# A change to a kernel

A Trainium2 kernel in raw Bass. Each change is traced through the code before it is run; then its result is given, and at the end why.

## The inputs

From the reference program:

~~~python
D_MODEL = 1024
BATCH = 1
SEQ = 1024
DEPTH = 1
DEC_BATCH = 8
DEC_SEQ = 1
PAST_LEN = 8192
PAGE_SIZE = 128
CONV_DIM = D_MODEL // 2
CONV_GROUPS = 8
CONV_WIDTH = 3
N_HEADS = 8
V_HEAD_DIM = (D_MODEL - CONV_DIM) // N_HEADS
QK_NOPE_DIM = 64
QK_ROPE_DIM = 32
Q_RANK = 384
KV_RANK = 256
MIX_DIM = CONV_DIM + N_HEADS * V_HEAD_DIM
IN_DIM = 3 * CONV_DIM + Q_RANK + KV_RANK + QK_ROPE_DIM
D_FF = -(-8 * D_MODEL // 768) * 256
ROPE_THETA = 10000.0
Q_BLOCK = 128
LN_EPS = 1e-5
RMS_EPS = 1e-6
ALPHA = (2 * DEPTH) ** 0.25
BETA = (8 * DEPTH) ** -0.25
SM_SCALE = (QK_NOPE_DIM + QK_ROPE_DIM) ** -0.5
NEG_INF = -1e30
kernel_name = 'hymba_conv_mla_deepnorm_adaln_step'
_drawn_inputs = setup_inputs
def setup_inputs(seed: int = 0) -> dict:
    key = jax.random.key(seed)
    ks = jax.random.split(key, 26)
    f32 = jnp.float32
    n_pages = PAST_LEN // PAGE_SIZE
    n_phys = (5 * DEC_BATCH * n_pages) // 4
    def nrm(k, shape, s):
        return jax.random.normal(k, shape, f32) * s
    page_table = jax.random.permutation(ks[5], n_phys)[:DEC_BATCH * n_pages].reshape(DEC_BATCH, n_pages).astype(jnp.int32)
    return {
        'x_prompt': nrm(ks[0], (BATCH, SEQ, D_MODEL), 1.0),
        'x_sample': nrm(ks[1], (DEC_BATCH, DEC_SEQ, D_MODEL), 1.0),
        'cache_latent': nrm(ks[2], (DEPTH, n_phys, PAGE_SIZE, KV_RANK), 1.0),
        'cache_k_rope': nrm(ks[3], (DEPTH, n_phys, PAGE_SIZE, QK_ROPE_DIM), 1.0),
        'state_conv': nrm(ks[4], (DEPTH, DEC_BATCH, CONV_WIDTH - 1, CONV_DIM), 1.0),
        'page_table': page_table,
        'c_prompt': nrm(ks[6], (BATCH, D_MODEL), 1.0),
        'c_sample': nrm(ks[7], (DEC_BATCH, D_MODEL), 1.0),
        'w_ada': nrm(ks[8], (DEPTH, D_MODEL, 6 * D_MODEL), 0.1 * D_MODEL ** -0.5),
        'b_ada': nrm(ks[9], (DEPTH, 6 * D_MODEL), 0.01),
        'w_in': nrm(ks[10], (DEPTH, D_MODEL, IN_DIM), D_MODEL ** -0.5),
        'conv_w': nrm(ks[11], (DEPTH, CONV_WIDTH, CONV_DIM), CONV_WIDTH ** -0.5),
        'g_q': 1.0 + nrm(ks[12], (DEPTH, Q_RANK), 0.02),
        'g_kv': 1.0 + nrm(ks[13], (DEPTH, KV_RANK), 0.02),
        'w_uq': nrm(ks[14], (DEPTH, Q_RANK, N_HEADS, QK_NOPE_DIM + QK_ROPE_DIM), Q_RANK ** -0.5),
        'w_uk': nrm(ks[15], (DEPTH, KV_RANK, N_HEADS, QK_NOPE_DIM), KV_RANK ** -0.5),
        'w_uv': nrm(ks[16], (DEPTH, KV_RANK, N_HEADS, V_HEAD_DIM), KV_RANK ** -0.5),
        'w_o': nrm(ks[17], (DEPTH, MIX_DIM, D_MODEL), BETA * MIX_DIM ** -0.5),
        'ln1_g': 1.0 + nrm(ks[18], (DEPTH, D_MODEL), 0.02),
        'ln1_b': nrm(ks[19], (DEPTH, D_MODEL), 0.01),
        'w_gate': nrm(ks[20], (DEPTH, D_MODEL, D_FF), D_MODEL ** -0.5),
        'w_up': nrm(ks[21], (DEPTH, D_MODEL, D_FF), D_MODEL ** -0.5),
        'w_down': nrm(ks[22], (DEPTH, D_FF, D_MODEL), BETA * D_FF ** -0.5),
        'ln2_g': 1.0 + nrm(ks[23], (DEPTH, D_MODEL), 0.02),
        'ln2_b': nrm(ks[24], (DEPTH, D_MODEL), 0.01),
    }
def setup_inputs(seed=0):
    import zlib
    import numpy as np
    out = dict(_drawn_inputs(seed))
    spreads = {}
    factors = {'cache_latent': 8.0,
     'cache_k_rope': 8.0,
     'g_q': 8.0,
     'g_kv': 2.703,
     'ln1_g': 2.79,
     'ln1_b': 5.432,
     'ln2_g': 2.904,
     'ln2_b': 5.696}
    for name, (base, spread) in spreads.items():
        noise = np.random.default_rng([zlib.crc32(name.encode()), seed]).standard_normal(out[name].shape)
        drawn = base * np.exp(spread * noise) if base else spread * noise
        out[name] = __import__('jax').numpy.asarray(drawn.astype(out[name].dtype))
    for name, factor in factors.items():
        out[name] = (out[name] * factor).astype(out[name].dtype)
    return out
~~~

## The kernel

This version passes the check below. Parts that the changes do not touch are left out, as marked.

~~~python
from contextlib import ExitStack
import concourse.bass as bass
from concourse import mybir
F32 = mybir.dt.float32
F32R = mybir.dt.float32r
I32 = mybir.dt.int32
U32 = mybir.dt.uint32
ALU = mybir.AluOpType
ACT = mybir.ActivationFunctionType
AX_X = mybir.AxisListType.X
P = 128
D = 1024
KD = D // P
SEQ = 1024
NS = 8
TT = SEQ + NS
CONV = 512
# ... lines 18 to 20 left out
QR, KVR = 384, 256
# ... lines 22 to 30 left out
CH = [(0, 384), (384, 384), (768, TT - 768)]
NEG = -1e30
class Order:
    def __init__(self, eng, sem, base=0):
        self.eng, self.sem, self.base, self.n = eng, sem, base, 0
# ... lines 36 to 39 left out
    def wait(self):
        self.eng.wait_ge(self.sem, self.base + self.n)
    def then(self, ins):
        self.mark(ins).wait()
def wait(eng, sem, value):
    if not isinstance(value, int) or value > 0:
        eng.wait_ge(sem, value)
class Core:
    def __init__(self, nc, ctx):
        self.nc, self.ctx = nc, ctx
        self.stage_sems = []
        self.ps = ctx.enter_context(nc.psum_tensor("ps", [P, 8, 512], F32))
        self.ident = self.sb("ident", [P, P])
        self.modT = self.sb("modT", [P, 6 * KD, NS + 1])
        self.attn_sT = self.sb("attn_sT", [P, KC, NS])
    def sb(self, name, shape, dt=F32):
        return self.ctx.enter_context(self.nc.sbuf_tensor(name, shape, dt))
# ... lines 57 to 59 left out
    def lasting_sem(self, name):
        return self.ctx.enter_context(self.nc.semaphore(name))
# ... lines 62 to 81 left out
def phase_sample(core, io, S):
    nc = core.nc
    with ExitStack() as scope:
        def sb(name, shape, dt=F32):
            return scope.enter_context(nc.sbuf_tensor(name, shape, dt))
        sem = core.sem
        ps, ident, modT = core.ps, core.ident, core.modT
        ring = sb("ring", [P, RING, TOK * KVR])
# ... lines 90 to 185 left out
        with nc.Block() as block:
# ... lines 187 to 221 left out
            def _(pool):
# ... lines 223 to 230 left out
                def join(s):
                    pool.wait_ge(e_out, s + 1)
                    pool.wait_ge(o_out, GPS * (s + 1))
                    acc = o_row[:, s % 2, 0:KVR + 1]
# ... lines 235 to 324 left out
            def _(pe):
# ... lines 326 to 415 left out
                def score(g):
# ... lines 417 to 421 left out
                    for half in range(2):
                        for a in TILES_AT:
                            rows = slice(32 * a, 32 * a + 32)
# ... lines 425 to 428 left out
                    for a in TILES_AT:
                        rows = slice(32 * a, 32 * a + 32)
# ... lines 431 to 623 left out
class DecodeJoin:
    def __init__(self, core, scope, S):
        self.core, self.lat_s, self.s_new, self.last_stored = core, S["lat_s"], S["s_new"], S["last_stored"]
        self.rows_in, self.top_out, self.e_out, self.normed, self.turned, self.oT_out, self.valued, self.done = (
            core.lasting_sem("join_" + n) for n in ("rows_in", "top", "e", "normed", "turned", "oT", "valued", "done"))
        self.order = core.lasting_sem("join_order")
        self.fetches = NS + 2 * H
    def make_room(self, over, w_uv):
        self.w_uv = w_uv
        self.rows, self.lat_rows, self.s_rows, self.m_all, self.m_top, self.e_all, self.fin, self.den, self.oT = over(
            ("o_rows", [NS * H, PARTS, OW], F32), ("lat_rows", [NS * H, KVR], F32), ("s_rows", [NS * H, 1], F32),
            ("m_all", [NS * H, PARTS + 1], F32), ("m_top", [NS * H, 1], F32), ("e_all", [NS * H, PARTS + 1], F32),
            ("o_fin", [NS * H, KVR + 1], F32), ("den", [NS * H, 1], F32), ("oT_s", [P, KV, NS, H], F32))
# ... lines 637 to 644 left out
        order = Order(dve, self.order)
# ... lines 646 to 661 left out
    def turn(self, pe, bank):
        pe.wait_ge(self.normed, 1)
        for k in range(KV):
            last = pe.transpose(self.core.ps[:, bank, k * 64:(k + 1) * 64], self.fin[:, k * P:(k + 1) * P],
                                self.core.ident[0:64, 0:64])
        last.then_inc(self.turned, 1)
# ... lines 668 to 684 left out
def phase_input(core, io, M):
# ... lines 686 to 690 left out
    with ExitStack() as scope:
        def sb(name, shape, dt=F32):
            return scope.enter_context(nc.sbuf_tensor(name, shape, dt))
# ... lines 694 to 721 left out
        projected, sq1, squared, mean, root, normed = (sem(n) for n in (
# ... lines 723 to 741 left out
        NC = 3 * KC
        cols = [(n // 3) * P + CONV * (0, 2, 1)[n % 3] for n in range(NC)]
# ... lines 744 to 762 left out
        with nc.Block() as block:
# ... lines 764 to 810 left out
            def _(pe):
# ... lines 812 to 819 left out
                def turn(t):
                    pe.wait_ge(normed, t + 1)
                    wait(pe, t_lo, t)
                    if t == 0:
                        pe.wait_ge(order_s, 2)
                        pe.wait_ge(us_order, 1)
                    for k in range(KQ):
                        pe.transpose(ps[:, TB, k * P:(k + 1) * P], cn[:, t % 2, k * P:(k + 1) * P], ident[:])
                    for k in range(KV):
                        pe.transpose(ps[:, TB + 1, k * P:(k + 1) * P], cn[:, t % 2, QR + k * P:QR + (k + 1) * P], ident[:])
                    pe.transpose(ps[0:ROPE, TB + 1, 256:384], cn[:, t % 2, QR + KVR:], ident[:]).then_inc(turned, 1)
# ... lines 831 to 844 left out
                def convolve(u):
                    n, c = u // 3, u % 3
                    t0, tn = CH[c]
# ... lines 848 to 885 left out
            def _(act):
# ... lines 887 to 910 left out
                for t in range(NT):
# ... lines 912 to 919 left out
                    act.activation(stat[:, t % 2, 4:6], stat[:, t % 2, 2:4], ACT.Sqrt).then_inc(root, 1)
# ... lines 921 to 930 left out
                for n in range(NC):
# ... lines 932 to 939 left out
                    if n % 3 == 0:
                        for c, (t0, tn) in enumerate(CH):
# ... lines 942 to 944 left out
                            act.activation(hy[:, t0:t0 + tn], ps[:, u % 6, 0:tn], ACT.Copy).then_inc(read, 1)
                    if n % 3 == 2:
                        for c, (t0, tn) in enumerate(CH):
                            v = 3 * (n // 3) + c
                            act.wait_ge(gated, v + 1)
                            act.activation(Mc[:, 0, n // 3, t0:t0 + tn], o32[:, v % 2, 0:tn], ACT.Copy).then_inc(o_hi, 1)
            @block.gpsimd
            def _(pool):
                for n in range(2 * NT):
# ... lines 954 to 956 left out
                    pool.tensor_tensor(at[:, 1], u32[:].rearrange("p (k n) -> p k n", n=P), at[:, 0].bitcast(F32), ALU.subtract).then_inc(u_lo, 1)
# ... lines 958 to 960 left out
            def _(dve):
                order = Order(dve, order_s)
                usorder = Order(dve, us_order)
                def modulate(t, h):
# ... lines 965 to 972 left out
                    dve.tensor_tensor(at, at, shift, ALU.add).then_inc(x_32, 1)
                def low_w(k):
                    dve.wait_ge(wn_hi, k + 1)
                    dve.tensor_tensor(w_nat[1][:, k], wn_raw(k), w_nat[0][:, k].bitcast(F32), ALU.subtract).then_inc(wn_lo, 1)
                def lo(t):
# ... lines 978 to 984 left out
                    dve.tensor_tensor(krT[ROPE * 2:ROPE * 3, 1, tok], ps[0:ROPE, TB + 1, 256:384],
                                      krT[ROPE * 2:ROPE * 3, 0, tok].bitcast(F32), ALU.subtract).then_inc(t_lo, 1)
                def split_lo(j):
# ... lines 988 to 990 left out
                    dve.tensor_tensor(at[:, 1], raw[:, f], at[:, 0].bitcast(F32), ALU.subtract).then_inc(wc_lo, 1)
# ... lines 992 to 1008 left out
                for t in range(NT):
# ... lines 1010 to 1015 left out
                    dve.tensor_scalar(st[:, 3:4], st[:, 1:2], 1.0 / KVR, RMS_EPS, ALU.mult, ALU.add).then_inc(mean, 1)
# ... lines 1017 to 1028 left out
                    dve.wait_ge(root, t + 1)
                    order.then(dve.reciprocal(st[:, 4:6], st[:, 4:6]))
                    order.mark(dve.scalar_tensor_tensor(c[:, 0:QR], ps[:, b, 0:QR], st[:, 4:5], gq[:], ALU.mult, ALU.mult))
                    dve.scalar_tensor_tensor(c[:, QR:QR + KVR], ps[:, b + 1, 0:KVR], st[:, 5:6], gkv[:],
                                             ALU.mult, ALU.mult).then_inc(normed, 1)
# ... lines 1034 to 1049 left out
                for n in range(NC):
# ... lines 1051 to 1070 left out
                    if n % 3 == 2:
                        for c, (t0, tn) in enumerate(CH):
# ... lines 1073 to 1079 left out
                            dve.tensor_tensor(Mc[:, 1, k, t0:t0 + tn], o32[:, v % 2, 0:tn],
                                              Mc[:, 0, k, t0:t0 + tn].bitcast(F32), ALU.subtract).then_inc(o_lo, 1)
                dve.wait_ge(o_lo, 3 * KC)
class FirstHeads:
    def __init__(self, core, ahead):
        w = ahead["qkv_w"]
        self.raw, self.v_raw, self.mask = ahead["qk_raw"], ahead["v_raw"], ahead["mask"]
        self.uk = w[:, 0:2 * KV * P].rearrange("p (a k n) -> p a k n", a=2, n=P)
        self.uq = [w[:, (2 * KV + 2 * KQ * j) * P:(2 * KV + 2 * KQ * (j + 1)) * P].rearrange("p (a k n) -> p a k n", a=2, n=P) for j in range(2)]
        self.uv = w[:, 2 * D:4 * D].rearrange("p (a k n) -> p a k n", a=2, n=H * VD)
        self.uk_raw = self.raw[:, 0:KV * P].rearrange("p (k n) -> p k n", n=P)
        self.uq_raw = [self.raw[:, (KV + KQ * j) * P:(KV + KQ * (j + 1)) * P].rearrange("p (k n) -> p k n", n=P) for j in range(2)]
        self.qk_in, self.hi, self.lo, self.trig_in, self.mask_ok = (
            core.sem("first_" + n) for n in ("qk_in", "hi", "lo", "trig_in", "mask"))
        self.v_in = [core.sem("first_v_in0"), core.sem("first_v_in1")]
        self.parts = [(self.uk, self.uk_raw), (self.uq[0], self.uq_raw[0]), (self.uq[1], self.uq_raw[1])]
    def load(self, sp, io):
        uq_d = io["w_uq"][0].rearrange("(k p) h d -> p k h d", p=P)
        sp.dma_start(self.uk_raw, io["w_uk"][0].rearrange("(k p) h d -> p k (h d)", p=P)[:, :, 0:P]).then_inc(self.qk_in, 16)
        for j in range(2):
            for dst, src in ROTARY_COLUMNS:
                sp.dma_start(self.uq_raw[j][:, :, dst], uq_d[:, :, j, src]).then_inc(self.qk_in, 16)
# ... lines 1102 to 1114 left out
    def split_lo(self, dve, j):
        dve.wait_ge(self.hi, j + 1)
        if j < 3:
            w, raw = self.parts[j]
            dve.tensor_tensor(w[:, 1], raw, w[:, 0].bitcast(F32), ALU.subtract).then_inc(self.lo, 1)
        else:
            dve.tensor_tensor(self.uv[:, 1, j - 3], self.v_raw[:], self.uv[:, 0, j - 3].bitcast(F32), ALU.subtract).then_inc(self.lo, 1)
# ... lines 1122 to 1127 left out
def phase_prompt_attention(core, io, M):
# ... lines 1129 to 1134 left out
    with ExitStack() as scope:
        def sb(name, shape, dt=F32):
            return scope.enter_context(nc.sbuf_tensor(name, shape, dt))
# ... lines 1138 to 1156 left out
        first = M["first"]
# ... lines 1158 to 1194 left out
        BY_ACT = [(k0 == 0) if len(OF_UNIT[u]) == 2 else u % 2 == 0 for u, k0, n in BATCHES]
# ... lines 1196 to 1204 left out
        def copied(eng, b):
            done = sum(on_act == BY_ACT[b] for on_act in BY_ACT[:b + 1])
            eng.wait_ge(pt_act if BY_ACT[b] else pt_dve, done)
# ... lines 1208 to 1213 left out
        with nc.Block() as block:
            @block.sync
            def _(sp):
                uq_d = io["w_uq"][0].rearrange("(k p) h d -> p k h d", p=P)
                uk_d = io["w_uk"][0].rearrange("(k p) h d -> p k (h d)", p=P)
                def load_q(j):
                    for dst, src in ROTARY_COLUMNS:
                        sp.dma_start(uq_raw[:, :, dst], uq_d[:, :, j, src]).then_inc(uq_in[j % 2], 16)
# ... lines 1222 to 1235 left out
            def _(pool):
                def rotary(item):
# ... lines 1238 to 1240 left out
                    pool.tensor_tensor(r1[NOPE:HD], r1[NOPE:HD], r2[NOPE:HD], ALU.add).then_inc(r_sum, 1)
                    pool.wait_ge(r_hi, count(item))
                    pool.tensor_tensor(at[:, 1], r1[NOPE:HD], at[:, 0].bitcast(F32), ALU.subtract).then_inc(r_lo, 1)
                def out_lo(k):
# ... lines 1245 to 1248 left out
                    pool.tensor_tensor(at[:, 1], o32[:], at[:, 0].bitcast(F32), ALU.subtract).then_inc(a_lo, 1)
# ... lines 1250 to 1356 left out
            def _(pe):
# ... lines 1358 to 1366 left out
                def project(item):
# ... lines 1368 to 1370 left out
                    if kind == "q":
                        pe.wait_ge(*((uq_lo, i - 1) if i > 1 else (first.lo, 3)))
                        left = [[uq_of(i)[:, hl, k] for hl in range(2)] for k in range(KQ)]
                        right = [[cqT[:, hl, k, c * 512:(c + 1) * 512] for hl in range(2)] for k in range(KQ)]
                    if kind == "k":
                        pe.wait_ge(*((uk_lo, i) if i else (first.lo, 3)))
                        left = [[uk_of(i)[:, hl, k] for hl in range(2)] for k in range(KV)]
                        right = [[latT[:, hl, k, c * 512:(c + 1) * 512] for hl in range(2)] for k in range(KV)]
                    if kind == "v":
                        pe.wait_ge(first.lo, 5)
# ... lines 1381 to 1410 left out
                def turn(u):
                    pe.wait_ge(exp_out, u + 1)
                    for b in OF_UNIT[u]:
                        k0, n = BATCHES[b][1:]
                        if b >= 2:
                            copied(pe, b - 2)
                        emptied(TURN + b % 2)
                        for j in range(n):
                            last = pe.transpose(ps[:, TURN + b % 2, j * P:(j + 1) * P],
                                                prob[:, u % 2, (k0 + j) * P:(k0 + j + 1) * P], ident[:])
                        last.then_inc(turned, 1)
# ... lines 1422 to 1444 left out
                pe.wait_ge(M["join"].done, 2)
# ... lines 1446 to 1463 left out
            def _(dve):
                order = Order(dve, sample_set)
                def split_q(j):
                    dve.wait_ge(uq_hi, j - 1)
                    dve.tensor_tensor(uq2[:, j % 2, 1], uq_raw, uq2[:, j % 2, 0].bitcast(F32), ALU.subtract).then_inc(uq_lo, 1)
                def split_k(i):
                    dve.wait_ge(uk_hi, i)
                    dve.tensor_tensor(uk2[:, 1], uk, uk2[:, 0].bitcast(F32), ALU.subtract).then_inc(uk_lo, 1)
# ... lines 1472 to 1492 left out
                def inverse(k):
                    dve.wait_ge(exp_out, 4 * k + 4)
                    dve.reciprocal(sums[:, 4 * k:4 * k + 4], sums[:, 4 * k:4 * k + 4]).then_inc(inv_out, 1)
# ... lines 1496 to 1509 left out
                dve.wait_ge(first.mask_ok, 2)
                dve.tensor_copy(mask_r[:], first.mask[:]).then_inc(const_set, 1)
                dve.wait_ge(first.trig_in, 16)
# ... lines 1513 to 1516 left out
                for n in range(STEPS):
# ... lines 1518 to 1534 left out
                    if n == 12:
                        dve.wait_ge(const_late, 2)
                        order.then(dve.tensor_copy(Ma[:, 0, :, SEQ:], core.attn_sT[:]))
                        order.then(dve.tensor_tensor(Ma[:, 1, :, SEQ:], core.attn_sT[:], Ma[:, 0, :, SEQ:].bitcast(F32), ALU.subtract))
                dve.wait_ge(a_lo, NU // 4)
# ... lines 1540 to 1549 stand in the diff
        self.b = sb(name + "_b", [P, D])
        self.st = sb(name + "_st", [P, nb, 2, 6])
        self.mv = sb(name + "_mv", [P, nb, 5])
        self.g_d, self.b_d = g, b
        s = lambda n: core.sem(f"{name}_{n}")
        self.gb_in, self.x_in, self.turned = s("gb_in"), [s(f"x_in{j}") for j in range(nb)], s("turned")
        self.summed, self.var, self.root_out, self.normed = s("summed"), s("var"), s("root"), s("normed")
        self.scaled, self.done, self.order = s("scaled"), s("done"), s("order")
        self.recip, self.factored, self.scaled_dve = s("recip"), s("factored"), s("scaled_dve")
        self.done_dve = s("done_dve")
    def load_gb(self, eng):
# ... lines 1561 to 1571 stand in the diff
            last = pe.transpose(self.core.ps[0:rows, self.banks[t % nk] + m // 4, (m % 4) * P:(m % 4 + 1) * P],
# ... lines 1573 to 1579 stand in the diff
        dve.wait_ge(self.x_in[s], 16 * (t // self.nb + 1))
        if freed:
            freed(dve, t)
        dve.scalar_tensor_tensor(y, self.x[0:rows, s], ALPHA,
                                 self.core.ps[0:rows, b:b + 2, :].rearrange("p b n -> p (b n)"),
                                 ALU.mult, ALU.add).then_inc(self.summed, 1)
        dve.wait_ge(self.summed, t + 1)
        for h in range(2):
            last = dve.bn_stats(st[:, h], y[:, h * 512:(h + 1) * 512])
        last.then_inc(self.order, 1)
        dve.wait_ge(self.order, 2 * t + 1)
        dve.bn_aggr(mv[:, 0:2], st.rearrange("p a b -> p (a b)")).then_inc(self.order, 1)
# ... lines 1592 to 1613 stand in the diff
        freed(dve, t)
        dve.scalar_tensor_tensor(self.y[0:rows, s], self.x[0:rows, s], ALPHA,
# ... lines 1616 to 1622 stand in the diff
            last = dve.bn_stats(st[:, h], y[:, h * 512:(h + 1) * 512])
        last.then_inc(self.order, 1)
        dve.wait_ge(self.order, 2 * t + 1)
# ... lines 1626 to 1646 stand in the diff
    def __init__(self, core):
        sb = core.nc.sbuf_tensor
        with ExitStack() as here:
            self.cq = here.enter_context(sb("wo_in_cq", [P, 2 * KQ, 2, 512], F32R))
            self.lat = here.enter_context(sb("wo_in_lat", [P, 4, 512], F32R))
            self.raw = here.enter_context(sb("wo_head_raw", [P, 2, KD * P], F32))
        self.w_in = [core.lasting_sem("head_in0"), core.lasting_sem("head_in1")]
        self.hi, self.lo = core.lasting_sem("head_hi"), core.lasting_sem("head_lo")
# ... lines 1655 to 1670 left out
    def split_lo(self, dve, m):
        dve.wait_ge(self.hi, m + 1)
        dve.tensor_tensor(self.at(m, 1), self.raw_of(m), self.at(m, 0).bitcast(F32), ALU.subtract).then_inc(self.lo, 1)
    def products(self, pe, X, ps, m, ks):
        t0, tn = CH[0]
        for k in ks:
            for i, (a, x) in enumerate(split_passes([self.w(m, hl, k) for hl in range(2)], [X(hl, k)[:, t0:t0 + tn] for hl in range(2)])):
                last = pe.matmul(ps[:, self.BANKS[m], 0:tn], a, x, start=k == 0 and i == 0, stop=k == KD - 1 and i == 2)
        return last
def phase_output_ffn(core, io, M):
    nc = core.nc
    ps, ident, modT = core.ps, core.ident, core.modT
    sem = core.sem
    X, Xh, head = M["X"], M["Xh"], M["head"]
# ... lines 1685 to 1690 stand in the diff
        with ExitStack() as s:
            wo = f32(s, "wo_hl", [P, KD, 2, KD, P], F32R)
            yT = f32(s, "yT", [P, 2, KD, 384])
            tiles = dict(ln1_y=f32(s, "ln1_y", [P, 3, D]))
            us = f32(s, "u2_s", [P, KD, NS])
            tiles["ln1_st"] = f32(s, "ln1_st", [P, 3, 2, 6])
            tiles["ln1_mv"] = f32(s, "ln1_mv", [P, 3, 5])
# ... lines 1698 to 1702 left out
            tiles["ln1_x"] = f32(s, "ln1_x", [P, 3, D])
            tiles["ln1_g"], tiles["ln1_b"] = f32(s, "ln1_g", [P, D]), f32(s, "ln1_b", [P, D])
        w = f32(outer, "wf_hl", [P, 2, 2, 2, KD, P], F32R)
        wd = f32(outer, "wd_hl", [P, 2, 2, D], F32R)
        hid = f32(outer, "hid", [P, 2, 2, TT], F32R)
        gate, h32 = f32(outer, "gate", [P, 2, 384]), f32(outer, "h32", [P, 2, 384])
        acc = f32(outer, "acc", [P, KD, TT])
        with ExitStack() as s:
# ... lines 1711 to 1720 stand in the diff
        x1_stored = [sem(f"x1_stored{j}") for j in range(3)]
        cs_turned, cs_out, cs_stored, us_order = sem("cs_turned"), sem("cs_out"), sem("cs_stored"), sem("us2_order")
        wo_d = io["w_o"][0].rearrange("(k p) (m n) -> m p k n", p=P, n=P)
# ... lines 1724 to 1749 left out
        def freed(dve, t):
            if t >= 3:
                dve.wait_ge(stored[t % 3], 16 * (t // 3))
        with nc.Block() as block:
            @block.sync
            def _(sp):
                def body(i):
                    for s in range(2):
                        n = i * 2 + s
                        gu_done, d_done = (x if isinstance(i, int) else sp.to_reg(x) for x in (n * 2 - 2, n - 1))
                        cols = bass.ds(n * P, P)
                        for j, d in enumerate((wg_d, wu_d)):
# ... lines 1762 to 1764 left out
                            sp.dma_start(raw[:, s, j], d[:, :, cols]).then_inc(gu_in[s], 16)
# ... lines 1766 to 1782 left out
                for t in range(9):
                    rows = TILES[t][1]
                    norm1.wait_done(sp, t)
                    sp.dma_start(io["x1_scratch"][t * P:t * P + rows, :], norm1.y[0:rows, t % 3]).then_inc(x1_stored[t % 3], 16)
                    if t + 3 < 9:
                        norm1.load_x(sp, t + 3)
                    if t == 6:
                        sp.wait_ge(norm1.summed, 9)
# ... lines 1791 to 1798 left out
                sp.wait_ge(d_lo, NF)
                norm.load_x(sp, 0)
                norm.load_gb(sp)
# ... lines 1802 to 1811 stand in the diff
                for j in range(3):
                    sp.wait_ge(stored[j], 48)
# ... lines 1814 to 1822 stand in the diff
                    rows = TILES[t][1]
                    if what == "z":
                        if t % 3 == 0:
# ... lines 1826 to 1830 left out
                        t0 = t * P - CH[t // 3][0]
                        norm1.turn(pe, t, lambda m: y_at(t // 3)[:, m, t0:t0 + rows])
                    else:
                        norm1.wait_done(pe, t)
                        if t < 6:
                            wait(pe, u_lo, 2 * t)
                        elif t < 8:
                            pe.wait_ge(norm1.summed, t + 2)
# ... lines 1839 to 1846 left out
                def gate_up(g, bank, s, c):
                    t0, tn = CH[c]
# ... lines 1849 to 1855 left out
                def down_sum(c, q):
                    t0, tn = CH[c]
                    m, j = q % KD, 0
                    for s in range(2):
                        for a, x in split_passes([wd[:, s, hl, m * P:(m + 1) * P] for hl in range(2)],
                                                 [hid[:, s, hl, t0:t0 + tn] for hl in range(2)]):
# ... lines 1862 to 1864 left out
                def body(i):
# ... lines 1866 to 1873 left out
                    for c in range(3):
                        pe.wait_ge(h_lo, i * 6 + 4 + c)
                        for q in range(8 * c, 8 * c + 8):
# ... lines 1877 to 1888 stand in the diff
                pe.wait_ge(gated, 1)
                for k in range(KC):
                    last = pe.transpose(ps[0:2 + NS, 7, k * P:(k + 1) * P], kept[:, k], ident[:])
                last.then_inc(cs_turned, 1)
                for c, (t0, tn) in enumerate(CH):
                    for m in range(HEAD if c == 0 else 0, KD):
# ... lines 1895 to 1899 left out
                        for k in range(KD):
                            for a, x in split_passes([head.w(m, hl, k) if m < HEAD else wo[:, m, hl, k] for hl in range(2)],
                                                     [X(hl, k)[:, t0:t0 + tn] for hl in range(2)]):
# ... lines 1903 to 1934 left out
                for c in range(3):
# ... lines 1936 to 1948 left out
                    if c:
                        turn_z(3 * c - 1)
                        pe.wait_ge(norm.summed, 3 * c)
# ... lines 1952 to 1960 left out
            def _(act):
# ... lines 1962 to 1979 left out
                def hidden(at, b, s, c, before, reused=None):
                    t0, tn = CH[c]
# ... lines 1982 to 1988 left out
                    act.activation(hid[:, s, 0, t0:t0 + tn], h32[:, b, 0:tn], ACT.Copy).then_inc(h_hi, 1)
                def body(i):
                    for s in range(2):
# ... lines 1992 to 1997 left out
                            split_gu(0, i + 2)
                        act.wait_ge(d_in[s], i * 16 + 16)
                        act.wait_ge(down, i * 24)
# ... lines 2001 to 2010 stand in the diff
                def normal(t):
                    norm.root(act, t)
                    norm.scale(act, t)
                late = []
                for c, (t0, tn) in enumerate(CH):
                    for m in range(KD):
# ... lines 2017 to 2021 left out
                        if c == 2:
                            if m == 0:
                                act.wait_ge(norm1.turned, 3)
# ... lines 2025 to 2056 left out
                for c in range(3):
                    if c:
                        gate_z(c - 1)
# ... lines 2060 to 2065 left out
                            split_d(s)
                    else:
                        norm.root(act, 3 * c - 3)
                    hidden(at + 1, 1, 1, c, True, (LAST - 1) * 24 + 8 * (c + 1))
# ... lines 2070 to 2079 stand in the diff
                def event(what, t):
                    if what == "z":
                        norm1.stats(dve, t, freed1)
                        norm1.factors(dve, t)
                    elif t < 8:
                        for h in range(2):
                            dve.wait_ge(back, 2 * t + h + 1)
                            order_u.then(dve.tensor_tensor(four(t, h), four(t, h), factor(4, h), ALU.mult))
                            dve.tensor_tensor(four(t, h), four(t, h), factor(3, h), ALU.add).then_inc(u_32, 1)
                        for h in range(2):
                            dve.wait_ge(u_hi, 2 * t + h + 1)
                            dve.tensor_tensor(Xh[h][:, 1, :, t * P:(t + 1) * P], four(t, h),
                                              Xh[h][:, 0, :, t * P:(t + 1) * P].bitcast(F32), ALU.subtract).then_inc(u_lo, 1)
                    else:
                        for h in range(2):
# ... lines 2095 to 2100 left out
                            dve.tensor_tensor(Xh[h][:, 1, :, SEQ:], part, Xh[h][:, 0, :, SEQ:].bitcast(F32),
                                              ALU.subtract).then_inc(u_lo, 1)
                def split_lo(s, n):
                    for j in range(2):
                        dve.wait_ge(gu_hi, n * 2 + j + 1)
                        dve.tensor_tensor(w[:, s, j, 1], raw[:, s, j], w[:, s, j, 0].bitcast(F32), ALU.subtract).then_inc(gu_lo, 1)
                def split_d(s, n):
                    dve.wait_ge(d_hi, n + 1)
                    dve.tensor_tensor(wd[:, s, 1], raw_d[:, s], wd[:, s, 0].bitcast(F32), ALU.subtract).then_inc(d_lo, 1)
                def hidden(at, b, s, c, before):
                    t0, tn = CH[c]
# ... lines 2112 to 2117 left out
                    dve.tensor_tensor(hid[:, s, 1, t0:t0 + tn], h32[:, b, 0:tn],
                                      hid[:, s, 0, t0:t0 + tn].bitcast(F32), ALU.subtract).then_inc(h_lo, 1)
                def add(base, q):
                    t0, tn = CH[q // KD]
# ... lines 2122 to 2125 left out
                    dve.tensor_tensor(at, ps[:, 4 + q % 4, 0:tn], at, ALU.add).then_inc(added, 1)
# ... lines 2127 to 2137 left out
                for m in range(HEAD, KD):
                    dve.wait_ge(w_hi, m - HEAD + 1)
                    dve.tensor_tensor(wo[:, m, 1], wo_raw[:, m % 2], wo[:, m, 0].bitcast(F32), ALU.subtract).then_inc(w_lo, 1)
# ... lines 2141 to 2169 left out
                for q in range(24):
                    t0, tn = CH[q // KD]
                    dve.wait_ge(down, q + 1)
                    dve.tensor_copy(acc[:, q % KD, t0:t0 + tn], ps[:, 4 + q % 4, 0:tn]).then_inc(added, 1)
# ... lines 2174 to 2176 left out
                for c in range(3):
# ... lines 2178 to 2183 left out
                    else:
                        norm.sum(dve, t, freed)
                        norm.sum(dve, t + 1, freed)
                        norm.moments(dve, t)
                    hidden(at + 1, 1, 1, c, True)
                    if c:
                        norm.factors(dve, t)
                        norm.sum(dve, t + 2, freed)
                    for m in range(KD):
                        add(LAST * 24, 8 * c + m)
                        if c and m in (1, 4):
                            norm.moments(dve, t + (1 if m == 1 else 2))
                        if c and m in (2, 5):
# ... lines 2197 to 2209 stand in the diff
        io["o_scratch"] = nc.dram_tensor("o_scratch", [NS, PARTS, H, OW], F32, kind="Internal").ap()
        new_token = dict(lat_s=core.sb("lat_s", [NS, KVR]), s_new=core.sb("s_new", [NS, H]),
                         last_stored=core.lasting_sem("last_stored"))
        ahead = dict(x_in=[core.lasting_sem(f"ahead_x{t}") for t in range(2)], wn_in=[core.lasting_sem(f"ahead_w{t}") for t in range(2)])
        with ExitStack() as below:
            for name, cols in (("mix", 2 * 2 * KC * TT), ("kept", KC * (2 + NS)), ("cq_lat", 2 * (KQ + KV) * SEQ),
                               ("u", 2 * KD * TT), ("state_conv_T", KC * NS * 2 + KC * 3)):
                below.enter_context(nc.sbuf_tensor(name + "_below", [P, cols], F32))
            ahead["x_nat"] = below.enter_context(nc.sbuf_tensor("x_nat", [P, 2, D], F32))
            ahead["wn_raw"] = below.enter_context(nc.sbuf_tensor("wn_raw", [P, 2, NAT], F32))
        decode_scope = ExitStack()
        with decode_scope:
            def sb(name, shape, dt=F32):
                return decode_scope.enter_context(nc.sbuf_tensor(name, shape, dt))
            S = dict(new_token, ahead=ahead, kr_s=sb("kr_s", [NS, ROPE]),
# ... lines 2225 to 2230 left out
def prompt(core, io, new_token, ahead):
    nc = core.nc
    io["x1_scratch"] = nc.dram_tensor("x1_scratch", [TT, D], F32, kind="Internal").ap()
    with ExitStack() as behind:
# ... lines 2235 to 2237 left out
        ahead["qkv_w"] = behind.enter_context(nc.sbuf_tensor("qkv_w", [P, 4 * D], F32R))
        ahead["qk_raw"] = behind.enter_context(nc.sbuf_tensor("qk_raw", [P, D], F32))
        ahead["mask"] = behind.enter_context(nc.sbuf_tensor("mask", [P, P], F32))
# ... lines 2241 to 2243 left out
        ahead["v_raw"] = behind.enter_context(nc.sbuf_tensor("v_raw", [P, H * VD], F32))
    Mc, Ma = core.sb("mix_conv", [P, 2, KC, TT], F32R), core.sb("mix_attn", [P, 2, KC, TT], F32R)
    c_flat, a_flat = (m[:].rearrange("p a k t -> p (a k t)") for m in (Mc, Ma))
    M = dict(ahead=ahead, wn_in_Mc=wn_in_Mc, wn_in_Ma=wn_in_Ma, Mc=Mc, Ma=Ma, Xh=(Mc, Ma), X=lambda hl, k: (Mc, Ma)[k // KC][:, hl, k % KC, :],
# ... lines 2248 to 2250 left out
    with ExitStack() as scope:
        def sb(name, shape, dt=F32):
            return scope.enter_context(nc.sbuf_tensor(name, shape, dt))
        M["head"] = OutputHead(core)
        M["cqT"], M["latT"] = sb("cqT_hl", [P, 2, KQ, SEQ], F32R), sb("latT_hl", [P, 2, KV, SEQ], F32R)
        with ExitStack() as inner:
            M["U"] = inner.enter_context(nc.sbuf_tensor("U", [P, 2, KD, TT], F32R))
            M["stateT"] = inner.enter_context(nc.sbuf_tensor("stateT", [P, KC, NS, 2], F32))
            M["convT"] = inner.enter_context(nc.sbuf_tensor("convT", [P, KC, 3], F32))
# ... lines 2260 to 2286 left out
    arrays, io = {}, {}
    for name, a in given.items():
        arrays[f"in_{name}"] = a
        io[name] = nc.dram_tensor(f"in_{name}", a.shape, mybir.dt.from_np(a.dtype), kind="ExternalInput").ap()
    for name, shape in _OUTS:
        io[name] = nc.dram_tensor(f"out_{name}", shape, F32, kind="ExternalOutput").ap()
# ... lines 2293 to 2295 left out
~~~

## The check

Each version is built for the chip and then run in the instruction-level simulator with its race detector on. The run must end, and the outputs must be finite and agree with the reference within bounds. A version can fail by a data race, a semaphore race, a deadlock, NaN or inf, wrong values, a read of memory that it has not written, or a refusal by the build. The simulator fills memory that was never written with NaN and refuses most reads of bytes that still belong to an earlier tile.

## Change 1, to the kernel above

~~~diff
--- before.py
+++ after.py
@@ -1540,10 +1540,10 @@
 TILES = [(t, P) for t in range(SEQ // P)] + [(SEQ // P, NS)]
 CHT = [[0, 1, 2], [3, 4, 5], [6, 7, 8]]
 class Norm:
-    def __init__(self, core, sb, name, x_rows, g, b, banks, buffers, pool_cols):
+    def __init__(self, core, sb, name, x_rows, g, b, banks, buffers, tiles):
         self.core, self.banks, self.x_rows = core, banks, x_rows
         self.nb = nb = buffers
-        self.pool_cols = pool_cols
+        self.tiles = tiles
         self.x = sb(name + "_x", [P, nb, D])
         self.y = sb(name + "_y", [P, nb, D])
         self.g = sb(name + "_g", [P, D])
@@ -1561,11 +1561,11 @@
         eng.dma_start(self.g[:], self.g_d.partition_broadcast(P)).then_inc(self.gb_in, 16)
         eng.dma_start(self.b[:], self.b_d.partition_broadcast(P)).then_inc(self.gb_in, 16)
     def load_x(self, eng, t):
-        rows = TILES[t][1]
+        rows = self.tiles[t][1]
         wait(eng, self.summed, t - self.nb + 1)
         eng.dma_start(self.x[0:rows, t % self.nb], self.x_rows(t)).then_inc(self.x_in[t % self.nb], 16)
     def turn(self, pe, t, zT):
-        rows = TILES[t][1]
+        rows = self.tiles[t][1]
         nk = len(self.banks)
         wait(pe, self.summed, t - nk + 1)
         for m in range(KD):
@@ -1573,7 +1573,7 @@
                                 zT(m), self.core.ident[:])
         last.then_inc(self.turned, 1)
     def stats(self, dve, t, freed=None):
-        rows, s = TILES[t][1], t % self.nb
+        rows, s = self.tiles[t][1], t % self.nb
         b = self.banks[t % len(self.banks)]
         y, st, mv = self.y[0:rows, s], self.st[0:rows, s], self.mv[0:rows, s]
         dve.wait_ge(self.turned, t + 1)
@@ -1592,22 +1592,22 @@
         dve.wait_ge(self.order, 2 * t + 2)
         dve.tensor_scalar(mv[:, 2:3], mv[:, 1:2], LN_EPS, None, ALU.add).then_inc(self.var, 1)
     def root(self, act, t):
-        rows, mv = TILES[t][1], self.mv[0:TILES[t][1], t % self.nb]
+        rows, mv = self.tiles[t][1], self.mv[0:self.tiles[t][1], t % self.nb]
         act.wait_ge(self.var, t + 1)
         act.activation(mv[:, 3:4], mv[:, 2:3], ACT.Sqrt).then_inc(self.root_out, 1)
     def factors(self, dve, t):
-        mv = self.mv[0:TILES[t][1], t % self.nb]
+        mv = self.mv[0:self.tiles[t][1], t % self.nb]
         dve.wait_ge(self.root_out, t + 1)
         dve.reciprocal(mv[:, 3:4], mv[:, 3:4]).then_inc(self.recip, 1)
         dve.wait_ge(self.recip, t + 1)
         dve.tensor_scalar(mv[:, 4:5], mv[:, 0:1], mv[:, 3:4], -1.0, ALU.mult, ALU.mult).then_inc(self.factored, 1)
     def scale(self, act, t):
-        rows, s = TILES[t][1], t % self.nb
+        rows, s = self.tiles[t][1], t % self.nb
         y, mv = self.y[0:rows, s], self.mv[0:rows, s]
         act.wait_ge(self.factored, t + 1)
         act.activation(y, y, ACT.Identity, bias=mv[:, 4:5], scale=mv[:, 3:4]).then_inc(self.normed, 1)
     def sum(self, dve, t, freed):
-        rows, s = TILES[t][1], t % self.nb
+        rows, s = self.tiles[t][1], t % self.nb
         b = self.banks[t % len(self.banks)]
         dve.wait_ge(self.turned, t + 1)
         dve.wait_ge(self.x_in[s], 16 * (t // self.nb + 1))
@@ -1616,7 +1616,7 @@
                                  self.core.ps[0:rows, b:b + 2, :].rearrange("p b n -> p (b n)"),
                                  ALU.mult, ALU.add).then_inc(self.summed, 1)
     def moments(self, dve, t):
-        rows, s = TILES[t][1], t % self.nb
+        rows, s = self.tiles[t][1], t % self.nb
         y, st, mv = self.y[0:rows, s], self.st[0:rows, s], self.mv[0:rows, s]
         dve.wait_ge(self.summed, t + 1)
         for h in range(2):
@@ -1626,21 +1626,27 @@
         dve.bn_aggr(mv[:, 0:2], st.rearrange("p a b -> p (a b)")).then_inc(self.order, 1)
         dve.wait_ge(self.order, 2 * t + 2)
         dve.tensor_scalar(mv[:, 2:3], mv[:, 1:2], LN_EPS, None, ALU.add).then_inc(self.var, 1)
-    def affine(self, eng, t, on_pool, cols=None, first=0):
-        rows, s = TILES[t][1], t % self.nb
-        cols = slice(0, cols or self.pool_cols) if on_pool else slice(self.pool_cols, D)
-        scaled, done = (self.scaled, self.done) if on_pool else (self.scaled_dve, self.done_dve)
-        y = self.y[0:rows, s, cols]
-        if t == first:
-            eng.wait_ge(self.gb_in, 32)
-        eng.wait_ge(self.normed, t + 1)
-        eng.tensor_tensor(y, y, self.g[0:rows, cols], ALU.mult).then_inc(scaled, 1)
-        eng.wait_ge(scaled, t - first + 1)
-        eng.tensor_tensor(y, y, self.b[0:rows, cols], ALU.add).then_inc(done, 1)
+    def affine(self, pool, t):
+        rows, s = self.tiles[t][1], t % self.nb
+        y = self.y[0:rows, s]
+        if t == 0:
+            pool.wait_ge(self.gb_in, 32)
+        pool.wait_ge(self.normed, t + 1)
+        pool.tensor_tensor(y, y, self.g[0:rows], ALU.mult).then_inc(self.scaled, 1)
+        pool.wait_ge(self.scaled, t + 1)
+        pool.tensor_tensor(y, y, self.b[0:rows], ALU.add).then_inc(self.done, 1)
+    def affine_from_moments(self, dve, t, k):
+        rows, s = self.tiles[t][1], t % self.nb
+        y, mv = self.y[0:rows, s], self.mv[0:rows, s]
+        dve.wait_ge(self.gb_in, 32)
+        dve.scalar_tensor_tensor(y, y, mv[:, 0:1], self.g[0:rows], ALU.subtract, ALU.mult).then_inc(self.scaled_dve, 1)
+        dve.wait_ge(self.root_out, t + 1)
+        dve.reciprocal(mv[:, 3:4], mv[:, 3:4]).then_inc(self.recip, 1)
+        dve.wait_ge(self.recip, t + 1)
+        dve.wait_ge(self.scaled_dve, k)
+        dve.scalar_tensor_tensor(y, y, mv[:, 3:4], self.b[0:rows], ALU.mult, ALU.add).then_inc(self.done_dve, 1)
     def wait_done(self, eng, t):
         eng.wait_ge(self.done, t + 1)
-        if self.pool_cols < D:
-            eng.wait_ge(self.done_dve, t + 1)
 class OutputHead:
     PARTS_OF_W = 4
     BANKS = (7, 0, 1, 2)
@@ -1685,6 +1691,8 @@
     HEAD = head.PARTS_OF_W
     NF = FF // P
     LAST = NF // 2 - 1
+    TILES2 = TILES[0:6] + [TILES[8], TILES[6], TILES[7]]
+    ON_POOL = 7
     with ExitStack() as outer:
         def f32(scope, name, shape, dt=F32):
             return scope.enter_context(nc.sbuf_tensor(name, shape, dt))
@@ -1711,10 +1719,10 @@
             raw, raw_d = f32(s, "wf_raw", [P, 2, 2, KD, P]), f32(s, "wd_raw", [P, 2, D])
         def x_rows(t):
             return io["x_prompt"][0, t * P:(t + 1) * P, :] if t < 8 else io["x_sample"].rearrange("b s d -> (b s) d")
-        norm1 = Norm(core, lambda name, shape: tiles[name], "ln1", x_rows, io["ln1_g"][0], io["ln1_b"][0], (4, 6), 3, D)
+        norm1 = Norm(core, lambda name, shape: tiles[name], "ln1", x_rows, io["ln1_g"][0], io["ln1_b"][0], (4, 6), 3, TILES)
         norm = Norm(core, lambda name, shape: f32(outer, name, shape), "ln2",
-                    lambda t: io["x1_scratch"][t * P:t * P + TILES[t][1], :],
-                    io["ln2_g"][0], io["ln2_b"][0], (4, 6), 3, 768)
+                    lambda t: io["x1_scratch"][TILES2[t][0]:TILES2[t][0] + TILES2[t][1], :],
+                    io["ln2_g"][0], io["ln2_b"][0], (4, 6), 3, TILES2)
         w_in_s = [sem("wo_in0"), sem("wo_in1")]
         w_hi, w_lo, summed, gated, gated_s = (sem("wo_" + n) for n in ("hi", "lo", "summed", "gated", "gated_s"))
         back, u_order, u_32, u_hi, u_lo = (sem("u2_" + n) for n in ("back", "order", "32", "hi", "lo"))
@@ -1802,10 +1810,12 @@
                 norm.load_x(sp, 1)
                 norm.load_x(sp, 2)
                 for t in range(9):
-                    rows = TILES[t][1]
-                    dst = io["y_prompt"][0, t * P:(t + 1) * P, :] if t < 8 else io["y_sample"].rearrange("b s d -> (b s) d")
-                    sp.wait_ge(norm.done, t + 1)
-                    wait(sp, norm.done_dve, t - 5)
+                    t0, rows = TILES2[t]
+                    dst = io["y_prompt"][0, t0:t0 + rows, :] if t0 < SEQ else io["y_sample"].rearrange("b s d -> (b s) d")
+                    if t < ON_POOL:
+                        sp.wait_ge(norm.done, t + 1)
+                    else:
+                        sp.wait_ge(norm.done_dve, t - ON_POOL + 1)
                     sp.dma_start(dst, norm.y[0:rows, t % 3]).then_inc(stored[t % 3], 16)
                     if t + 3 < 9:
                         norm.load_x(sp, t + 3)
@@ -1814,9 +1824,9 @@
             @block.gpsimd
             def _(pool):
                 for t in range(9):
-                    norm1.affine(pool, t, True)
-                for t in range(9):
-                    norm.affine(pool, t, True, cols=D if t < 6 else 768)
+                    norm1.affine(pool, t)
+                for t in range(ON_POOL):
+                    norm.affine(pool, t)
             @block.tensor
             def _(pe):
                 def event(what, t):
@@ -1877,12 +1887,12 @@
                             pe.wait_ge(added, i * 24 + q - 3)
                             down_sum(c, q)
                 def turn_z(t):
-                    rows = TILES[t][1]
-                    if t == 8:
+                    t0, rows = TILES2[t]
+                    if t0 == SEQ:
                         pe.wait_ge(zs_gated, 1)
                     else:
                         pe.wait_ge(z_gated, 8 * (t // 3 + 1))
-                    norm.turn(pe, t, lambda m: acc[:, m, t * P:t * P + rows])
+                    norm.turn(pe, t, lambda m: acc[:, m, t0:t0 + rows])
                 pe.wait_ge(*M["attention_done"])
                 for m in range(HEAD):
                     head.products(pe, X, ps, m, range(KC, KD)).then_inc(summed, 1)
@@ -2001,10 +2011,10 @@
                         split_d(s)
                         for c in range(3):
                             hidden(n * 3 + c, (s * 3 + c) % 2, s, c, True, (i - 1) * 24 + 8 * (c + 1))
-                def gate_z(c):
+                def gate_z(c, ms=range(KD)):
                     t0, tn = CH[c]
                     n = min(tn, SEQ - t0)
-                    for m in range(KD):
+                    for m in ms:
                         act.wait_ge(added, LAST * 24 + 8 * c + m + 1)
                         act.activation(acc[:, m, t0:t0 + n], acc[:, m, t0:t0 + n], ACT.Copy,
                                        scale=modT[:, 5 * KD + m, NS:NS + 1]).then_inc(z_gated, 1)
@@ -2070,10 +2080,13 @@
                     if c:
                         norm.scale(act, 3 * c - 3)
                         normal(3 * c - 2)
+                        if c == 2:
+                            gate_z(2, range(0, 4))
                         normal(3 * c - 1)
-                gate_z(2)
-                for t in CHT[2]:
-                    normal(t)
+                gate_z(2, range(4, KD))
+                normal(6)
+                norm.root(act, 7)
+                norm.root(act, 8)
             @block.vector
             def _(dve):
                 order, order_u = Order(dve, us_order), Order(dve, u_order)
@@ -2197,13 +2210,15 @@
                             norm.factors(dve, t + (1 if m == 2 else 2))
                 dve.wait_ge(added, LAST * 24 + 24)
                 dve.tensor_tensor(acc[:, :, SEQ:], acc[:, :, SEQ:], modT[:, 5 * KD:, 0:NS], ALU.mult).then_inc(zs_gated, 1)
-                for t in CHT[2]:
-                    norm.sum(dve, t, freed)
-                    norm.moments(dve, t)
-                    norm.factors(dve, t)
-                    if t > 6:
-                        norm.affine(dve, t - 1, False, first=6)
-                norm.affine(dve, 8, False, first=6)
+                norm.sum(dve, 6, freed)
+                norm.moments(dve, 6)
+                norm.sum(dve, 7, freed)
+                norm.factors(dve, 6)
+                norm.moments(dve, 7)
+                norm.affine_from_moments(dve, 7, 1)
+                norm.sum(dve, 8, freed)
+                norm.moments(dve, 8)
+                norm.affine_from_moments(dve, 8, 2)
 def build(nc, io):
     with ExitStack() as ctx:
         core = Core(nc, ctx)
~~~

### Trace

1. The hunks, in order.
- `Norm.__init__`: `pool_cols` gives way to `tiles`; `load_x`, `turn`, `stats`, `root`, `factors`, `scale`, `sum` and `moments` take rows from `self.tiles`.
- `affine` runs only on the pool, full width. `affine_from_moments` is new on DVE (`scaled_dve`, `recip`, `done_dve`). `wait_done` waits on `done` only.
- `TILES2 = TILES[0:6] + [TILES[8], TILES[6], TILES[7]]` and `ON_POOL = 7` are new.
- `norm1` gets `TILES`. `norm` gets `TILES2`, with its `x1_scratch` rows taken from `TILES2[t][0]`.
- The sync store loop takes `t0, rows = TILES2[t]` and picks its semaphore by `ON_POOL`.
- Pool: `norm1.affine` for 9 tiles, `norm.affine` for 7.
- PE `turn_z`: columns `t0:t0 + rows` of `acc`, and the test `t0 == SEQ`.
- ACT: `gate_z` takes a range; four gates move before `normal(5)`; tiles 7 and 8 get only `root`.
- DVE tail: reordered sums, moments and the new affine.

2. `norm1` with `TILES`. Rows are 128 for t = 0..7 and 8 for t = 8, as before. Its affine covered D columns on the pool already, so `done` reaches 9 by the same two instructions per tile. The removed `done_dve` wait was inactive there, because `pool_cols` was D. No change of behaviour for `norm1`.

3. The DVE tail: does it meet its semaphores? After the loop, tiles 0..5 are complete. `sum(6)` makes `summed` 7; `moments(6)` waits `order` 13 and then 14. `sum(7)` waits `freed`, `stored[1]` at 32, the store of tile 4. `factors(6)` waits `root_out` 7, supplied by `normal(6)`. `moments(7)` waits `order` 15 and 16, then raises `var` to 8. In `affine_from_moments(7, 1)`, `mv[:, 0:1]` comes from `bn_aggr`, completed by the `order` 16 wait. The first pass writes y and raises `scaled_dve` to 1, ACT's `root(7)` makes `root_out` 8, and the reciprocal makes `recip` 8. The last pass waits `scaled_dve` 1. Tile 8 repeats this with 9, 9 and k = 2. Every target is reached exactly.

4. Operands of the new instructions: `scalar_tensor_tensor` has y and g or b in SBUF, all starting at partition 0, with `[rows, 1]` fp32 scalars. That is one start quadrant, so the Trainium skill's VectorE page gives no hang case for two SBUF inputs. The algebra is (y − mean)·g·rstd + b, which equals the old form.

5. ACT gates: could the early `gate_z(2, range(0, 4))` deadlock? It waits `added` up to `LAST*24 + 20`, the fourth add of c = 2. Before that DVE does `moments(4)` at m = 1 and `factors(4)` at m = 2, which needs `root_out` 5. ACT gives that in `normal(4)`, ahead of the gates. DVE's `factors(5)` at m = 5 waits for `root(5)`, which comes after the four gates, and those need adds 0..3 only. In the printed lines the order holds. `z_gated` totals 8 + 8 + 4 + 4 = 24, and a target of 24 needs them all. PE's product waits for c = 2 are left out.

6. What does `TILES2[t][0]` contain? The diff's context gives `TILES = [(t, P) for t in range(SEQ // P)] + [(SEQ // P, NS)]`. The first entry is the tile index, not a row offset: (0,128), (1,128) up to (7,128), then (8,8). So `TILES2` is (0,128), (1,128), (2,128), (3,128), (4,128), (5,128), (8,8), (6,128), (7,128). The old code multiplied by P everywhere. The new code uses the index as an offset in three places.

7. `turn_z` with those numbers. t = 0 reads columns 0:128, correct. t = 1 reads 1:129 where 128:256 is due. t = 5 reads 5:133. t = 6 has t0 = 8, so `t0 == SEQ` is false; it waits `z_gated` 24 and reads 8:16 in place of 1024:1032. All these columns lie in chunk 0, gated before `z_gated` reaches 8, so each read is ordered after its writer; it only takes wrong data. `zs_gated` is never waited on, but nobody reads the sample columns.

8. The loads of `x1_scratch` shift alike: rows 1:129 for t = 1, 8:16 for t = 6. They stay in bounds and in written rows. The waits on `x1_stored` before the first load sit in left-out lines, so no ordering verdict is taken there.

9. The stores, with real numbers. `t0 < SEQ` always holds, as the greatest t0 is 8, so every store goes to `y_prompt`. t = 0 writes rows 0:128, t = 1 rows 1:129, t = 2 rows 2:130, on through 7:135. The stores of tiles 0 and 1 share rows 1 to 127. Does anything order them? The second store waits `norm.done` 2, which follows from the pool's affine of tile 1 and its sum. `freed` waits on `stored` only from t = 3, so tile 1's chain holds no wait on `stored[0]`. The intervening `load_x(3)` waits on `summed`. Both stores are issued from the sync engine, and the Trainium skill on DMA states that two DMAs through the same engine or queue are not ordered in completion; only the completion semaphore orders them. So two DRAM writes to the same bytes stand unordered, on any schedule.

10. Are later consequences independent? Rows 135:1024 of `y_prompt` and all of `y_sample` are never written by this loop, its only printed writer. Unwritten memory is NaN-filled, so the outputs would not be finite. Even the written rows would hold overlapping wrong data. The final `stored[j]` waits at 48 are met, three stores per slot, so the run itself can end.

11. Weighing. The semaphore counts, the new DVE operands and the ACT reordering hold. The fault is the index used as a row offset. The first store pair already overlaps in DRAM with no wait between, during the run; the unwritten outputs are met only when the results are compared. The forecast is a data race on `y_prompt`, with NaN in the unwritten outputs as the fallback should the overlap pass unreported.

Verdict before the run: it fails with a data race (chance of passing: 2 in 100).

### Result

The version failed with a data race.

~~~text
RaceCondition: Single-core race (core 0)
WRITE(out_y_prompt) without proper synchronization with prior op WRITE(out_y_prompt) that updates y_stored0 to 16, but this WRITE only waited on y_stored0 >= 0. Both are SDMA packets (numbered per (queue, engine) ring, over the whole run, in the order their producers registered them): prior is packets on HWDGE queue of SP (qSPDynamicHW) engines 0,1,2,3,4,5,6,7,8,9,10,11,12,13,14,15 (#269 on engine 0); current is packets on HWDGE queue of SP (qSPDynamicHW) engines 0,1,2,3,4,5,6,7,8,9,10,11,12,13,14,15 (#271 on engine 0): the two DMAs spray these bytes over their engines differently (or the simu [cut]
Prior Instruction I-10394 :  SP DMACopy wait:S[ln2_done]>=1 out=[dt.float32@out_y_prompt_set:[[1024, 128], [1, 1024]]] in=[dt.float32@ln2_y_set:[[3072, 128], [1, 1024]]] queue=qSPDynamicHW mode=Copy oob_is_err=True cce_op=AluOpType.bypass single_packet=False ant_dge_precooked=True  update:S[y_stored0]+=16
Current Instruction I-10398 :  SP DMACopy wait:S[ln2_done]>=2 out=[dt.float32@out_y_prompt_set+1024:[[1024, 128], [1, 1024]]] in=[dt.float32@ln2_y_set+1024:[[3072, 128], [1, 1024]]] queue=qSPDynamicHW mode=Copy oob_is_err=True cce_op=AluOpType.bypass single_packet=False ant_dge_precooked=True  update:S[y_stored1]+=16
~~~

## Trying a fix

Steps 6 and 9 found it: the prior store, waiting `ln2_done` 1, starts at element 0; the current one, waiting 2, at 1024, one row on, not 128. The message is cut after both. A repair can put row offsets in `TILES2`, serving loads, `turn_z` and stores together.

~~~diff
--- before.py
+++ after.py
@@ -1692,5 +1692,5 @@
     NF = FF // P
     LAST = NF // 2 - 1
-    TILES2 = TILES[0:6] + [TILES[8], TILES[6], TILES[7]]
+    TILES2 = [(t * P, rows) for t, rows in TILES[0:6] + [TILES[8], TILES[6], TILES[7]]]
     ON_POOL = 7
     with ExitStack() as outer:
~~~

The starts become 0, 128 up to 640, then 1024, 768 and 896, so the nine stores are disjoint and cover both outputs. The sample tile now meets `t0 == SEQ` and waits `zs_gated`, which follows all adds. Counts stay as traced. The new risk is that scratch rows 1024 to 1031 load at t = 6; the left-out lines before `load_x(sp, 0)` likely wait for every scratch store. The left-out PE tail could still hide a second fault. Chance of passing: 90 in 100.

The patched version passed the check.

The pass confirms that disjoint row offsets end the race and, with the other two readers of `TILES2`, give values within bounds; it was not run on a chip. The patch cures the fault and keeps the reordering. It adds no wait to the code; the sample tile's `turn_z` now takes the printed `zs_gated` wait in place of `z_gated` 24. The three uses were not tested apart. By the code, multiplying by `P` at each use, the tests against `SEQ` included, would also do. The cause's "cut after both" is false: the cut stands before both instruction lines. The forecast guessed at the left-out scratch waits.

## Why change 1 failed

The deciding rule is in the Trainium skill's DMA page: DMAs through the same engine or queue are unordered in completion without the completion semaphore. In the passing kernel the first stores had no wait between them either; `t * P` kept their rows disjoint. On a chip which store lands last on the contested bytes would be undefined. By the code's addressing both stores carry the same tokens' results there, so the damage that shows would be that most of `y_prompt` and all of `y_sample` stay unwritten by this loop (not run).

The trace in hindsight. The forecast was right. Step 6 decided it by reading the first field of `TILES` as an index, and step 9 carried it to the pair of stores that the message names. Both hold. Step 10 is false where it says that the written rows would hold wrong data: `turn_z`, the scratch load and the store all use the same `t0`, so the result for token r is stored in row r whichever tile computes it, apart from rounding where tiles 7 and 8 use the new affine. The "wrong data" of step 7 is wrong only against the tile that was meant, not against the row where it is stored.

The patched version settles the doubts of steps 3, 4 and 5 as far as the simulator goes: the DVE tail, the new operands and the moved gates pass. The shifted columns of step 7, the shifted scratch rows of step 8 and the unwritten outputs of step 10 have the same source and are absent from the patched version; their own effect was not run. Steps 5 and 8 left points open on left-out lines and drew no finding from them.

To carry over. When a change replaces `t * P` by a field of a table, read the table's definition for the field's unit and compute the first two destination ranges; sharing one queue does not order stores whose ranges overlap, and a wait on the earlier completion semaphore does.
